# A change to a kernel

A Trainium2 kernel in Tile. Each change is traced through the code before it is run; then its result is given, and at the end why.

## The inputs

From the reference program:

~~~python
D_MODEL = 1024
BATCH = 1
SEQ = 2048
DEPTH = 1
CONV_WIDTH = D_MODEL
CONV_KERNEL = 31
HEAD_DIM = 64
N_Q_HEADS = 16
N_KV_HEADS = 4
GROUP = N_Q_HEADS // N_KV_HEADS
ATTN_WIDTH = N_Q_HEADS * HEAD_DIM
KV_WIDTH = N_KV_HEADS * HEAD_DIM
WINDOW = 128
BLOCK = 128
ROPE_THETA = 10000.0
RMS_EPS = 1e-5
LN_EPS = 1e-5
N_BRANCHES = 2
SECTION_WIDTHS = (
    2 * CONV_WIDTH,
    CONV_WIDTH,
    ATTN_WIDTH,
    KV_WIDTH,
    KV_WIDTH,
    ATTN_WIDTH,
    N_BRANCHES * D_MODEL,
)
SPLIT_POINTS = tuple(int(v) for v in np.cumsum(SECTION_WIDTHS)[:-1])
IN_WIDTH = sum(SECTION_WIDTHS)
kernel_name = "hybrid_conformer_conv_swa_sink_gated_block"
_drawn_inputs = setup_inputs
def setup_inputs(seed: int = 0) -> dict:
    key = jax.random.key(seed)
    ks = jax.random.split(key, 13)
    f32 = jnp.float32
    x = jax.random.normal(ks[0], (BATCH, SEQ, D_MODEL), f32)
    norm_g = 1.0 + 0.02 * jax.random.normal(ks[1], (DEPTH, D_MODEL), f32)
    w_in = jax.random.normal(ks[2], (DEPTH, D_MODEL, IN_WIDTH), f32) * D_MODEL ** -0.5
    conv_dw_w = jax.random.normal(ks[3], (DEPTH, CONV_KERNEL, CONV_WIDTH), f32) * CONV_KERNEL ** -0.5
    conv_dw_b = 0.02 * jax.random.normal(ks[4], (DEPTH, CONV_WIDTH), f32)
    conv_ln_g = 1.0 + 0.02 * jax.random.normal(ks[5], (DEPTH, CONV_WIDTH), f32)
    conv_ln_b = 0.02 * jax.random.normal(ks[6], (DEPTH, CONV_WIDTH), f32)
    w_conv_out = jax.random.normal(ks[7], (DEPTH, CONV_WIDTH, D_MODEL), f32) * CONV_WIDTH ** -0.5
    attn_sinks = 0.5 * jax.random.normal(ks[8], (DEPTH, N_Q_HEADS), f32)
    w_attn_out = jax.random.normal(ks[9], (DEPTH, ATTN_WIDTH, D_MODEL), f32) * ATTN_WIDTH ** -0.5
    w_out = jax.random.normal(ks[10], (DEPTH, D_MODEL, D_MODEL), f32) * D_MODEL ** -0.5
    final_norm_g = 1.0 + 0.02 * jax.random.normal(ks[11], (D_MODEL,), f32)
    return {"x": x, "norm_g": norm_g, "w_in": w_in, "conv_dw_w": conv_dw_w,
            "conv_dw_b": conv_dw_b, "conv_ln_g": conv_ln_g, "conv_ln_b": conv_ln_b,
            "w_conv_out": w_conv_out, "attn_sinks": attn_sinks, "w_attn_out": w_attn_out,
            "w_out": w_out, "final_norm_g": final_norm_g}
def setup_inputs(seed=0):
    import zlib
    import numpy as np
    out = dict(_drawn_inputs(seed))
    spreads = {}
    factors = {'norm_g': 8.0,
     'conv_dw_b': 25.215,
     'conv_ln_g': 108.55,
     'conv_ln_b': 106.38,
     'attn_sinks': 200.0,
     'final_norm_g': 22.616}
    for name, (base, spread) in spreads.items():
        noise = np.random.default_rng([zlib.crc32(name.encode()), seed]).standard_normal(out[name].shape)
        drawn = base * np.exp(spread * noise) if base else spread * noise
        out[name] = __import__('jax').numpy.asarray(drawn.astype(out[name].dtype))
    for name, factor in factors.items():
        out[name] = (out[name] * factor).astype(out[name].dtype)
    return out
~~~

## The kernel

This version passes the check below. Parts that the changes do not touch are left out, as marked.

~~~python
from collections import deque
from contextlib import ExitStack
from itertools import cycle
import numpy as np
import concourse.bass as bass
import concourse.tile as tile
from concourse import mybir
from concourse._compat import with_exitstack
from concourse.masks import make_identity
F32 = mybir.dt.float32
F32R = mybir.dt.float32r
I32 = mybir.dt.int32
# ... lines 13 to 15 left out
P = 128
S = 2048
D = 1024
KC = D // P
T = 1024
NSWEEP = S // T
NB = T // P
TH = 512
TAPS = 31
HALO = TAPS - 1
HD = 64
NH = 16
NKV = 4
# ... lines 29 to 48 stand in the diff
    slots = ctx.enter_context(tc.tile_pool(name="slots", bufs=1))
    stage = ctx.enter_context(tc.tile_pool(name="stage", bufs=3))
    work = ctx.enter_context(tc.tile_pool(name="work", bufs=2))
    mm_ps = ctx.enter_context(tc.tile_pool(name="mm_ps", bufs=3, space=bass.MemoryType.PSUM))
    tp_ps = ctx.enter_context(tc.tile_pool(name="tp_ps", bufs=3, space=bass.MemoryType.PSUM))
# ... lines 54 to 62 stand in the diff
    H = [f"h{i}" for i in range(16)]
    A = [f"a{i}" for i in range(16)]
    C = [f"c{i}" for i in range(8)]
    WIDE = set(C) | {"a14", "a15", "h14", "h15"}
    def slot(tag, shape, dt, name):
        n = int(np.prod(shape[1:]))
        full = HALO + T + 2 if tag in WIDE else 1024
        t = slots.tile([P, full], dt, tag=tag, name=name)
        v = t[:, 0:n]
        if len(shape) == 3:
            v = v.rearrange("p (a b) -> p a b", b=shape[2])
        elif len(shape) == 4:
            v = v.rearrange("p (a b c) -> p a b c", b=shape[2], c=shape[3])
# ... lines 76 to 81 stand in the diff
            r0 = (4 * half + j) * P
            xs.append(slot(A[8 + 4 * half + j], [P, D], F32, f"xf{half}_{j}"))
            nc.sync.dma_start(out=xs[-1], in_=x2[r0:r0 + P, :])
        return xs
    x_first = load_first(0)
    ident_r = const.tile([P, P], F32R, name="ident_r")
    ident = f(ident_r)
    ident_0 = slot(A[1], [P, P], F32, "ident_0")
    make_identity(nc, ident_0)
    dve.tensor_copy(out=ident_r, in_=ident_0)
    ones_0 = slot(A[2], [P, P], F32, "ones_0")
    dve.memset(ones_0, 1.0 / D)
    ones = const.tile([P, P], F32R, name="ones")
    dve.tensor_copy(out=ones, in_=ones_0)
    causal = const.tile([P, P], F32, name="causal")
    dve.memset(causal, 1.0)
    pool.affine_select(out=causal, in_=causal, pattern=[[-1, P]], compare_op=ALU.is_ge, fill=0.0,
                       base=0, channel_multiplier=1)
    causal_i = causal.bitcast(I32).unsqueeze(1).broadcast_to([P, GQ, P])
    eps = const.tile([P, 2], F32, name="eps_t")
    dve.memset(eps, EPS)
    act.activation(out=eps[:, 1:2], in_=eps[:, 0:1], func=AF.Sqrt)
    eps = eps[:, 0:1]
    sink_bc = const.tile([P, NH], F32, name="sink_bc")
# ... lines 106 to 122 stand in the diff
    def cbias(c):
        return par[:, c, TAPS + 1:TAPS + 2]
    def lng(c):
        return par[:, c, TAPS + 2:TAPS + 3]
    def lnb(c):
        return par[:, c, TAPS + 3:TAPS + 4]
    glu_halo = const.tile([P, KC, HALO], F32, name="glu_halo")
# ... lines 130 to 137 stand in the diff
        bg = deque()
        soon = deque()
        bg_t = 0.0
        every = 2.0
        def spend(self, us):
            self.t += us
            if self.soon:
                self.soon.popleft()()
            while True:
                if self.bg and self.bg_t <= self.t:
                    self.bg.popleft()()
                    self.bg_t += self.every
# ... lines 150 to 156 stand in the diff
                        self.step(c[1], c[2])
                        break
                else:
                    return
        def step(self, chain, ok):
            got = next(chain, None)
            if got is not None:
                self.t += got[0]
# ... lines 165 to 170 stand in the diff
        def finish(self):
            self.finish_bg()
            while self.late:
                self.t = max(self.t, min(c[0] for c in self.late))
                self.spend(0.1)
        def run(self, items):
            held = None
            for item in items:
                item[0]()
                if held is not None:
                    for us in held[1]():
                        self.spend(us)
                held = item
            for us in held[1]():
                self.spend(us)
            self.finish()
    line = Line()
    def split_lo(out_, full, hi, eng):
        eng.tensor_tensor(out=out_, in0=full, in1=f(hi), op=ALU.subtract)
    def load_w(src, name):
        parts = []
        for kh in range(2):
            raw = stage.tile([P, 4, P], F32, tag="raw", name=f"raw_{name}{kh}")
            nc.sync.dma_start(out=raw, in_=src[:, 4 * kh:4 * kh + 4, :])
            hi = stage.tile([P, 4, P], F32R, tag="whi", name=f"whi_{name}{kh}")
            lo = stage.tile([P, 4, P], F32R, tag="wlo", name=f"wlo_{name}{kh}")
            act.copy(hi, raw)
# ... lines 198 to 209 stand in the diff
                    r = rhs(k, half)
                    for i, (a, b) in enumerate(((whi, r[:, 0, :]), (whi, r[:, 1, :]), (wlo, r[:, 0, :]))):
                        pe.matmul(out=ps, lhsT=a, rhs=b, start=(k == 0 and i == 0),
                                  stop=(k == KC - 1 and i == 2))
# ... lines 214 to 220 stand in the diff
    def make_tiles(tags, half, name):
        return [slot(tags[half * 8 + k], [P, 2, TH], F32R, f"{name}{half}_{k}") for k in range(KC)]
    raw_tags = cycle(("raw", "whi", "wlo"))
    def raw_tile(name):
        return stage.tile([P, TH], F32, tag=next(raw_tags), name=name)
    def build_h(s, b, tiles):
        r0 = s * T + b * P
        xt, ss = [], work.tile([P, 2], F32, tag="ss", name=f"ss{s}_{b}")
        for i in range(2):
            xh = raw_tile(f"x{s}_{b}_{i}")
            nc.sync.dma_start(out=xh, in_=x2[r0:r0 + P, i * TH:(i + 1) * TH])
            act.activation(out=t2k(f"sq{s}_{b}_{i}"), in_=xh, func=AF.Square,
                           accum_out=ss[:, i:i + 1])
            xt.append(xh)
        rs = work.tile([P, 2], F32, tag="rs", name=f"rs{s}_{b}")
        dve.tensor_tensor(out=rs[:, 0:1], in0=ss[:, 0:1], in1=ss[:, 1:2], op=ALU.add)
        act.activation(out=rs[:, 1:2], in_=rs[:, 0:1], func=AF.Sqrt, bias=eps, scale=1.0 / D)
        dve.reciprocal(out=rs[:, 0:1], in_=rs[:, 1:2])
        for i in range(2):
            dve.tensor_scalar(out=xt[i], in0=xt[i], scalar1=rs[:, 0:1], scalar2=None, op0=ALU.mult)
        yield 0.0, 8.0
        for i in range(2):
            tp = tp_ps.tile([P, 4, P], F32, tag="tp", name=f"tpx{s}_{b}_{i}")
# ... lines 244 to 248 left out
            c0 = (b % 4) * P
# ... lines 250 to 257 left out
    def build_h_first(half, xs):
        ss = work.tile([P, 2, 4], F32, tag="ss0", name=f"ssf{half}")
        for j in range(4):
            xt = xs[j]
            sq = slot(C[j], [P, D], F32, f"sqf{half}_{j}")
            act.activation(out=sq, in_=xt, func=AF.Square, accum_out=ss[:, 0, j:j + 1])
            act.activation(out=ss[:, 1, j:j + 1], in_=ss[:, 0, j:j + 1], func=AF.Sqrt, bias=eps,
                           scale=1.0 / D)
            dve.reciprocal(out=ss[:, 0, j:j + 1], in_=ss[:, 1, j:j + 1])
            dve.tensor_scalar(out=xt, in0=xt, scalar1=ss[:, 0, j:j + 1], scalar2=None, op0=ALU.mult)
        yield 0.0, 6.0
        if half == 1:
            ht[1] = make_tiles(h_tags[0], 1, "hT0_")
        for k in range(KC):
            tp = tp_ps.tile([P, 4, P], F32, tag="tp", name=f"tpf{half}_{k}")
            for j in range(4):
                pe.transpose(out=tp[:, j, :], in_=xs[j][:, k * P:(k + 1) * P], identity=ident)
            d = ht[half][k].rearrange("p a (j t) -> p a j t", t=P)
            act.activation(out=d[:, 0], in_=tp, func=AF.Copy, scale=g_norm[:, k, :])
            dve.scalar_tensor_tensor(out=d[:, 1], in0=tp, scalar=g_norm[:, k, :], in1=f(d[:, 0]),
                                     op0=ALU.mult, op1=ALU.subtract)
            yield 0.44, 0.8
# ... lines 280 to 282 left out
    def sweep(s):
        AT, HT = a_tags[s], h_tags[s]
# ... lines 285 to 287 left out
        hT = ht if s == 0 else list(ht)
        def h_rhs(k, half):
# ... lines 290 to 293 left out
        def conv_ops(c):
            ops = []
            def first():
# ... lines 297 to 299 left out
            def nxt(j):
                dve.scalar_tensor_tensor(out=cv[c], in0=glu[c][:, j:j + T], scalar=tap(c, j),
                                         in1=cv[c], op0=ALU.mult, op1=ALU.add)
                if j == TAPS - 1:
                    if not conv_done:
                        pool.tensor_copy(out=csum, in_=cv[c])
                    else:
                        pool.tensor_tensor(out=csum, in0=csum, in1=cv[c], op=ALU.add)
                    conv_done.append(c)
                    if len(conv_done) == KC:
                        line.start(ln_chain())
            ops.append(first)
            for j in range(1, TAPS):
                ops.append(lambda j=j: nxt(j))
            return ops
        def glu_items(c):
            def ev_b(half, ps):
                if half == 0:
                    glu[c] = slot(glu_slot[c], [P, HALO + T], F32, f"glu{s}_{c}")
                    pool.tensor_copy(out=glu[c][:, 0:HALO], in_=glu_halo[:, c, :])
                o = HALO + half * TH
                act.activation(out=glu[c][:, o:o + TH], in_=ps, func=AF.Sigmoid)
            def ev_a(half, ps):
                g = glu[c][:, HALO + half * TH:HALO + (half + 1) * TH]
                dve.tensor_tensor(out=g, in0=ps, in1=g, op=ALU.mult)
                if half == 1:
# ... lines 326 to 458 stand in the diff
            dve.scalar_tensor_tensor(out=ngm, in0=mx, scalar=SCALE, in1=nsink[:, hd], op0=ALU.mult,
                                     op1=ALU.min)
            dve.tensor_tensor(out=dlt, in0=sink_bc[:, hd], in1=ngm, op=ALU.add)
            act.activation(out=es, in_=dlt, func=AF.Exp)
            for h in range(GQ):
                act.activation(out=sb[:, h, :], in_=sb[:, h, :], func=AF.Exp, scale=SCALE,
                               bias=ngm[:, h:h + 1], accum_out=den[:, h:h + 1])
# ... lines 466 to 494 stand in the diff
                vv, pp = seq[i // 2]
                pe.matmul(out=ov, lhsT=vv, rhs=pp[:, i % 2], start=(i == 0), stop=(i == nm - 1))
            ovp = ov.rearrange("p (i r) q -> p i r q", r=2)
            for r, own, other in ((0, slice(0, HD), slice(HD, P)), (1, slice(HD, P), slice(0, HD))):
                act.copy(oT[own], ovp[other, :, r, :])
                dve.tensor_tensor(out=oT[own], in0=ovp[own, :, r, :], in1=oT[own], op=ALU.add)
            nc.sync.dma_start(
# ... lines 502 to 509 stand in the diff
            for half in range(2):
                full = src[:, half * TH:(half + 1) * TH]
                hi, lo = (t2k(f"{name}{p}{s}_{half}", F32R) for p in "hl")
                act.copy(hi, full)
                split_lo(lo, full, hi, dve)
                parts.append((hi, lo))
            return parts
        def ln_stats(parts, name):
            st = sc_ps.tile([P, T], F32, tag="sc", name=f"{name}{s}")
            for half in range(2):
                for i in range(2):
                    pe.matmul(out=st[:, half * TH:(half + 1) * TH], lhsT=ones, rhs=parts[half][i],
                              start=(i == 0), stop=(i == 1))
            return st
        def ln_center(c):
            dve.tensor_tensor(out=cv[c], in0=cv[c], in1=ln["mu"], op=ALU.subtract)
            if c == 0:
                ln["v"] = work.tile([P, T], F32, tag="ln0", name=f"vsum{s}", bufs=1)
# ... lines 528 to 541 left out
        def ln_chain():
            parts = ln_parts(csum, "csum")
            yield 0.0, LN_LAT[0]
            st = ln_stats(parts, "lnmu")
            ln["mu"] = slot(AT[15], [P, T], F32, f"mu{s}")
            act.copy(ln["mu"], st)
            line.every = LN_EVERY
            line.bg.extend([lambda c=c: ln_center(c) for c in range(KC)])
            line.bg.append(lambda: line.start(ln_chain2()))
            yield 4 * MM_US, 0.0
        def ln_chain2():
            parts = ln_parts(ln["v"], "vsum")
            yield 0.0, LN_LAT[1]
            st = ln_stats(parts, "lnvar")
            ln["r"] = slot(AT[14], [P, T], F32, f"rstd{s}")
            act.activation(out=ln["r"], in_=st, func=AF.Sqrt, bias=eps)
            work_ops = [lambda i=i: ln_recip(i) for i in range(4)]
            work_ops += [lambda c=c: ln_apply(c) for c in range(KC)]
            work_ops.append(lambda: ln.update(done=True))
            line.bg.extendleft(reversed(work_ops))
            yield 4 * MM_US, 0.0
        gates = [gate_item("ag", C_AGATE, AF.Silu, e) for e in range(KC)]
        gates += [gate_item("cg", C_CGATE, AF.Silu, e) for e in range(KC)]
# ... lines 565 to 588 stand in the diff
            dve.tensor_tensor(out=g, in0=g, in1=other(), op=ALU.mult)
            put_split(dst, g, dve)
        def a_op(e, h):
            aT[h][e] = slot(AT[8 * h + e], [P, 2, TH], F32R, f"aT{s}_{h}_{e}")
            gated(aT[h][e], "ag", e, h, lambda: load_gate("att", e, h))
        a_ops = [lambda e=e, h=h: a_op(e, h) for h in range(2) for e in range(KC)]
        u_ops = [lambda e=e, h=h: gated(uT[h][e], "cg", e, h, lambda: cv[e][:, h * TH:(h + 1) * TH])
                 for e in range(KC) for h in range(2)]
        def tail_chain(ops):
            line.bg.extend(ops)
# ... lines 599 to 605 stand in the diff
            line.bg.extend(u_ops)
        mp = {}
        def ya_item(e, first):
            def ev(half, ps):
                if half == 0:
# ... lines 611 to 617 stand in the diff
            def first_blocks():
                line.finish()
                start_u()
                yield from blocks()
            return prefetch, first_blocks
        mT = []
        def yc_item(e):
            def ev(half, ps):
                if not mT:
                    mT.extend(make_tiles(AT, h, f"mT{s}_") for h in range(2))
                g = load_gate("mc", e, half)
# ... lines 629 to 637 stand in the diff
        for e in range(KC):
            yield yc_item(e)
        gb = work.tile([P, D], F32, tag="ln0", name=f"gb{s}", bufs=1)
        nc.sync.dma_start(out=gb, in_=fin_g.partition_broadcast(P))
        y, yss = {}, {}
        nxt_h = s + 1 < NSWEEP
        if nxt_h:
            ht[:] = [make_tiles(h_tags[s + 1], 0, f"hT{s + 1}_"), None]
        wo = {}
        def load_wo(n, k):
            raw = raw_tile(f"rawo{s}_{n}_{k}")
            nc.sync.dma_start(out=raw, in_=wout[:, k, n * TH:(n + 1) * TH])
            w = slot(C[k], [P, 2, TH], F32R, f"wo{s}_{n}_{k}")
            act.copy(w[:, 0, :], raw)
            split_lo(w[:, 1, :], raw, w[:, 0, :], dve)
            wo[(n, k)] = w
        def finish_block(n, b, ps):
            r0 = s * T + b * P
            ns = slice(n * TH, (n + 1) * TH)
# ... lines 657 to 666 left out
            for i in range(parts):
                cols = slice(i * D // parts, (i + 1) * D // parts)
# ... lines 669 to 671 left out
        def out_item(n, b):
            r0 = s * T + b * P
            def prefetch():
                if n == 0:
                    y[b] = slot(HT[b], [P, T], F32, f"y{s}_{b}")
                    nc.sync.dma_start(out=y[b], in_=x2[r0:r0 + P, :])
                    yss[b] = work.tile([P, 2], F32, tag="yss", name=f"yss{s}_{b}", bufs=NB)
            def blocks():
                ps = mm_ps.tile([P, TH], F32, tag="mm", name=f"o{s}_{n}_{b}")
                c0 = (b % 4) * P
                for k in range(KC):
                    m, w = mT[b // 4][k], wo[(n, k)]
                    for i, (a, r) in enumerate(((m[:, 0], w[:, 0]), (m[:, 0], w[:, 1]), (m[:, 1], w[:, 0]))):
                        pe.matmul(out=ps, lhsT=a[:, c0:c0 + P], rhs=r, start=(k == 0 and i == 0),
                                  stop=(k == KC - 1 and i == 2))
                    if n == 0 and b == NB - 1:
                        load_wo(1, k)
                    if k == KC - 1:
                        finish_block(n, b, ps)
                    yield 3 * MM_US
                if nxt_h:
                    if n == 0 and b % 2 == 1:
                        line.start(build_h(s + 1, b // 2, ht[0]))
                    if n == 1 and 3 <= b < 7:
                        if b == 3:
                            ht[1] = make_tiles(h_tags[s + 1], 1, f"hT{s + 1}_")
                        line.start(build_h(s + 1, b + 1, ht[1]))
            return prefetch, blocks
        line.soon.extend([lambda k=k: load_wo(0, k) for k in range(KC)])
        for n in range(2):
# ... lines 702 to 724 stand in the diff
    with tile.TileContext(nc) as tc:
        with tc.manual_schedule(engines={nc.tensor.engine}):
            hybrid_block(tc, *args)
    r = _run(nc, [arrays], core_ids=[0])
    return r.results[0]["out_0_dram"]
~~~

## The check

Each version is built for the chip and then run in the instruction-level simulator with its race detector on. The run must end, and the outputs must be finite and agree with the reference within bounds. A version can fail by a data race, a semaphore race, a deadlock, NaN or inf, wrong values, a read of memory that it has not written, or a refusal by the build. The simulator fills memory that was never written with NaN and refuses most reads of bytes that still belong to an earlier tile. Tile gives a tile its slot at its first write; tiles of one tag take their slots in the order in which the code first writes them, while other ready work may be reordered; a deadlock over slots is found when the kernel is built.

## Change 1, to the kernel above

~~~diff
--- before.py
+++ after.py
@@ -29,20 +29,22 @@
 GQ = NH // NKV
 C_GLU_A, C_GLU_B, C_CGATE, C_Q, C_K, C_V, C_AGATE, C_MC, C_MA = (
     0, 1024, 2048, 3072, 4096, 4352, 4608, 5632, 6656)
-QKV = GQ * HD + 2 * HD
+HH = HD // 2
+E_Q, E_K = 3072 // P, 4096 // P
+NR = TAPS + 4
 EPS = 1e-5
 NEG = -1e30
-MM_US = 0.216
+MM_US = 0.2275
 LN_LAT = (9.0, 15.0)
 LN_EVERY = 2.4
-G_EVERY = 3
-G_FIRST = 3
+GLU_AFTER = (0, 6, 12, 17, 22, 27, 32, 37)
 CONV_EVERY = 2.2
-LAT = (10.0, 4.0, 15.0, 7.0)
+ATT_EVERY = 13.4
+LAT = (16.0, 12.0)
 SCALE = HD ** -0.5
 @with_exitstack
-def hybrid_block(ctx: ExitStack, tc: tile.TileContext, x, norm_g, w_in, conv_w, conv_b, ln_g, ln_b,
-                 w_conv, sinks, w_attn, w_out, fin_g, cos_t, sin_t, out):
+def hybrid_block(ctx: ExitStack, tc: tile.TileContext, x, par_d, w_in, w_conv, sinks, w_attn, w_out,
+                 fin_g, rope_t, out):
     nc = tc.nc
     pe, act, dve, pool = nc.tensor, nc.scalar, nc.vector, nc.gpsimd
     const = ctx.enter_context(tc.tile_pool(name="const", bufs=1))
@@ -54,9 +56,6 @@
     sc_ps = ctx.enter_context(tc.tile_pool(name="sc_ps", bufs=1, space=bass.MemoryType.PSUM))
     dram = ctx.enter_context(tc.tile_pool(name="dram", bufs=1, space=bass.MemoryType.DRAM))
     x2, out2 = x[0], out[0]
-    win = w_in[0].rearrange("(k p) e -> p k e", p=P)
-    wconv = w_conv[0].rearrange("(k p) e -> p k e", p=P)
-    wattn = w_attn[0].rearrange("(k p) e -> p k e", p=P)
     wout = w_out[0].rearrange("(k p) e -> p k e", p=P)
     def f(ap):
         return ap.bitcast(F32)
@@ -76,6 +75,10 @@
         return v
     def t2k(name, dt=F32):
         return work.tile([P, TH], dt, tag="t2k", name=name, bufs=5)
+    rot = {}
+    def next_of(key, tags):
+        rot.setdefault(key, cycle(range(len(tags))))
+        return tags[next(rot[key])]
     def load_first(half):
         xs = []
         for j in range(4):
@@ -106,17 +109,8 @@
     nsink = const.tile([P, NH], F32, name="nsink")
     nc.sync.dma_start(out=sink_bc, in_=sinks.partition_broadcast(P).rearrange("p o h -> p (o h)"))
     dve.tensor_scalar(out=nsink, in0=sink_bc, scalar1=-1.0, scalar2=None, op0=ALU.mult)
-    NR = TAPS + 4
-    rows = slot(A[0], [P, D], F32, "rows")
-    nc.sync.dma_start(out=rows[0:TAPS], in_=conv_w[0])
-    for i, r in enumerate((norm_g, conv_b, ln_g, ln_b)):
-        nc.sync.dma_start(out=rows[TAPS + i:TAPS + i + 1], in_=r)
     par = const.tile([P, KC, NR], F32, name="par")
-    tp = tp_ps.tile([P, 512], F32, tag="tp", name="tp_par")
-    for k in range(KC):
-        pe.transpose(out=tp[:, k * NR:(k + 1) * NR], in_=rows[0:NR, k * P:(k + 1) * P],
-                     identity=ident[0:NR, 0:NR])
-    dve.tensor_copy(out=par, in_=tp[:, 0:KC * NR].rearrange("p (k r) -> p k r", r=NR))
+    nc.sync.dma_start(out=par, in_=par_d)
     def tap(c, j):
         return par[:, c, j:j + 1]
     g_norm = par[:, :, TAPS:TAPS + 1]
@@ -130,8 +124,9 @@
     dve.memset(glu_halo, 0.0)
     spill = {n: dram.tile([NSWEEP * KC, P, T], F32, name=f"d_{n}")
              for n in ("att", "ag", "cg", "ma", "mc")}
-    d_kh = dram.tile([NKV, P, 2 * P], F32, name="d_kh")
-    d_vh = dram.tile([NKV, P, 2 * HD], F32, name="d_vh")
+    d_q = dram.tile([2, 2, P, S // P, GQ, P], F32, name="d_q")
+    d_k = dram.tile([2, 2, P, S], F32, name="d_k")
+    v_halo = const.tile([P, NKV, 2, HD], F32R, name="v_halo")
     class Line:
         t = 0.0
         late = []
@@ -150,7 +145,7 @@
                     continue
                 if not self.bg:
                     self.bg_t = max(self.bg_t, self.t)
-                due = [c for c in self.late if c[0] <= self.t]
+                due = sorted((c for c in self.late if c[0] <= self.t), key=lambda c: c[0])
                 for c in due:
                     if c[2]():
                         self.late.remove(c)
@@ -165,6 +160,8 @@
                 self.late.append((self.t + got[1], chain, ok))
         def start(self, chain, ok=lambda: True):
             self.step(chain, ok)
+        def after(self, us, chain):
+            self.late.append((self.t + us, chain, lambda: True))
         def finish_bg(self):
             while self.bg:
                 self.bg.popleft()()
@@ -198,12 +195,12 @@
             split_lo(lo, raw, hi, pool)
             parts.append((hi, lo))
         return lambda k: (parts[k // 4][0][:, k % 4, :], parts[k // 4][1][:, k % 4, :])
-    def project(src, rhs, name, evac):
+    def project(src, rhs, name, evac, halves=(0, 1)):
         got = {}
         def prefetch():
             got["w"] = load_w(src, name)
         def blocks():
-            for half in range(2):
+            for half in halves:
                 ps = mm_ps.tile([P, TH], F32, tag="mm", name=f"mm_{name}{half}")
                 for k in range(KC):
                     whi, wlo = got["w"](k)
@@ -214,7 +211,9 @@
                     if k == KC - 1:
                         evac(half, ps)
                     yield 3 * MM_US
-        return prefetch, blocks
+        def by_halves():
+            return [project(src, rhs, f"{name}{h}", evac, (h,)) for h in range(2)]
+        return prefetch, blocks, by_halves
     def put_split(dst, src32, lo_eng):
         act.copy(dst[:, 0, :], src32)
         split_lo(dst[:, 1, :], src32, dst[:, 0, :], lo_eng)
@@ -326,133 +325,119 @@
                     if s + 1 < NSWEEP:
                         pool.tensor_copy(out=glu_halo[:, c, :], in_=glu[c][:, T:T + HALO])
                     line.bg.extend(conv_ops(c))
-            return [project(win[:, :, C_GLU_B + c * P:C_GLU_B + (c + 1) * P], h_rhs, f"gb{s}_{c}", ev_b),
-                    project(win[:, :, C_GLU_A + c * P:C_GLU_A + (c + 1) * P], h_rhs, f"ga{s}_{c}", ev_a)]
+            return [project(w_in[C_GLU_B // P + c], h_rhs, f"gb{s}_{c}", ev_b),
+                    project(w_in[C_GLU_A // P + c], h_rhs, f"ga{s}_{c}", ev_a)]
         def gate_item(kind, col, func, e):
             def ev(half, ps):
                 g = t2k(f"{kind}{s}_{e}_{half}")
                 act.activation(out=g, in_=ps, func=func)
                 nc.sync.dma_start(out=spill[kind][s * KC + e, :, half * TH:(half + 1) * TH], in_=g)
-            return project(win[:, :, col + e * P:col + (e + 1) * P], h_rhs, f"{kind}{s}_{e}", ev)
+            return project(w_in[col // P + e], h_rhs, f"{kind}{s}_{e}", ev)
         def load_gate(kind, e, half):
             g = t2k(f"l{kind}{s}_{e}_{half}")
             nc.sync.dma_start(out=g, in_=spill[kind][s * KC + e, :, half * TH:(half + 1) * TH])
             return g
-        wq, kt, vt = {}, {}, {}
-        def load_qkv(g):
-            tiles, wq[g] = {}, []
-            def load(k):
-                kp, j = divmod(k, 2)
-                if j == 0:
-                    tiles["hi"] = slot(AT[2 * kp], [P, 2, QKV], F32R, f"wqh{s}_{g}_{kp}")
-                    tiles["lo"] = slot(AT[2 * kp + 1], [P, 2, QKV], F32R, f"wql{s}_{g}_{kp}")
-                hi, lo = tiles["hi"][:, j, :], tiles["lo"][:, j, :]
-                if s == g == 0:
-                    raw = slot(H[8 + k], [P, QKV], F32, f"rawq{s}_{g}_{k}")
-                else:
-                    raw = stage.tile([P, QKV], F32, tag="raw", name=f"rawq{s}_{g}_{k}")
-                nc.sync.dma_start(out=raw[:, 0:GQ * HD],
-                                  in_=win[:, k, C_Q + g * GQ * HD:C_Q + (g + 1) * GQ * HD])
-                kv = win[:, k, C_K:C_K + 2 * NKV * HD].rearrange("p (a b) -> p a b", a=2)
-                nc.sync.dma_start(out=raw[:, GQ * HD:QKV].rearrange("p (a b) -> p a b", a=2),
-                                  in_=kv[:, :, g * HD:(g + 1) * HD])
-                act.copy(hi, raw)
-                split_lo(lo, raw, hi, pool)
-                wq[g].append((hi, lo))
-            return [lambda k=k: load(k) for k in range(KC)]
-        done = {}
-        def unit_item(g, b):
-            got = {}
-            def prefetch():
-                blk = s * NB + b
-                cs = work.tile([P, 2, HD], F32, tag="cs", name=f"cs{s}_{g}_{b}", bufs=2)
-                nc.sync.dma_start(out=cs[:, 0, :], in_=cos_t[blk * P:(blk + 1) * P, :])
-                nc.sync.dma_start(out=cs[:, 1, :], in_=sin_t[blk * P:(blk + 1) * P, :])
-                got["cs"] = cs
-            def blocks():
-                ps = mm_ps.tile([P, TH], F32, tag="mm", name=f"qkv{s}_{g}_{b}")
-                c0 = (b % 4) * P
-                for k in range(KC):
-                    hk = hT[b // 4][k]
-                    whi, wlo = wq[g][k]
-                    for i, (a, w) in enumerate(((hk[:, 0], whi), (hk[:, 0], wlo), (hk[:, 1], whi))):
-                        pe.matmul(out=ps[:, 0:QKV], lhsT=a[:, c0:c0 + P], rhs=w,
-                                  start=(k == 0 and i == 0), stop=(k == KC - 1 and i == 2))
-                    if k == KC - 1:
-                        n = g * NB + b
-                        done[n] = 0
-                        line.start(attention(g, b, got["cs"], ps),
-                                   lambda: n == 0 or done[n - 1] > min(done[n] + 1, 4))
-                    yield 3 * MM_US * QKV / TH
-            return prefetch, blocks
-        def attention(g, b, cs, ps):
+        cs = {}
+        def load_rope():
+            for half in range(2):
+                cs[half] = slot(AT[11 + half], [P, 2, TH], F32, f"cs{s}_{half}")
+                t0 = s * T + half * TH
+                nc.sync.dma_start(out=cs[half], in_=rope_t[:, :, t0:t0 + TH])
+        def rope_items(name, e, store):
+            first = {}
+            def ev_a(half, ps):
+                t = first[half] = slot(AT[4 + half], [P, 2, TH], F32, f"ra{s}_{name}_{half}")
+                dve.tensor_tensor(out=t[:, 0, :], in0=ps, in1=cs[half][:, 0, :], op=ALU.mult)
+                dve.tensor_tensor(out=t[:, 1, :], in0=ps, in1=cs[half][:, 1, :], op=ALU.mult)
+            def ev_b(half, ps):
+                a = first[half]
+                b = slot(AT[6], [P, 2, TH], F32, f"rb{s}_{name}_{half}")
+                dve.tensor_tensor(out=b[:, 1, :], in0=ps, in1=cs[half][:, 1, :], op=ALU.mult)
+                dve.tensor_tensor(out=b[:, 0, :], in0=ps, in1=cs[half][:, 0, :], op=ALU.mult)
+                pool.tensor_tensor(out=a[:, 0, :], in0=a[:, 0, :], in1=b[:, 1, :], op=ALU.subtract)
+                pool.tensor_tensor(out=a[:, 1, :], in0=a[:, 1, :], in1=b[:, 0, :], op=ALU.add)
+                for i in range(2):
+                    hl = slot(next_of("hl", AT[7:11]), [P, 2, TH], F32R, f"hl{s}_{name}_{half}_{i}")
+                    put_split(hl, a[:, i, :], dve)
+                    store(i, half, f(hl))
+            return [project(w_in[e], h_rhs, f"{name}a{s}", ev_a),
+                    project(w_in[e + 1], h_rhs, f"{name}b{s}", ev_b)]
+        def store_k(i, half, hl):
+            t0 = s * T + half * TH
+            nc.sync.dma_start(out=d_k[:, i, :, t0:t0 + TH].rearrange("a p t -> p a t"), in_=hl)
+        def store_q(r):
+            def store(i, half, hl):
+                b0 = s * NB + 4 * half
+                for a in range(2):
+                    nc.sync.dma_start(out=d_q[a, i, :, b0:b0 + 4, r, :],
+                                      in_=hl[:, a, :].rearrange("p (b t) -> p b t", t=P))
+            return store
+        vt = {}
+        def v_item(i):
+            def chain(half, vs):
+                yield 0.0, 3.0
+                tp = tp_ps.tile([P, 4, P], F32, tag="tp", name=f"tpv{s}_{i}_{half}")
+                for j in range(4):
+                    pe.transpose(out=tp[:, j, :], in_=vs[:, j * P:(j + 1) * P], identity=ident)
+                for j in range(2):
+                    bp = 2 * half + j
+                    if i == 0:
+                        vt[bp] = slot(AT[bp], [P, 2, NKV, 2 * HD], F32R, f"vt{s}_{bp}")
+                    src = tp[:, 2 * j:2 * j + 2, :].rearrange("p b (g d) -> p b g d", d=HD)
+                    hi, lo = (vt[bp][:, :, 2 * i:2 * i + 2, a * HD:(a + 1) * HD] for a in range(2))
+                    act.copy(hi, src)
+                    split_lo(lo, src, hi, dve)
+                yield 0.44, 0.0
+            def ev(half, ps):
+                vs = t2k(f"vs{s}_{i}_{half}")
+                act.copy(vs, ps)
+                line.start(chain(half, vs))
+            return project(w_in[C_V // P + i], h_rhs, f"v{i}{s}", ev)
+        def v_of(g, b):
+            if b < 0:
+                return v_halo[:, g]
+            return vt[b // 2][:, b % 2, g, :]
+        done, qk = {}, {}
+        def load_qk(n):
+            if n >= NKV * NB:
+                return
+            g, b = divmod(n, NB)
+            blk = s * NB + b
+            t = slot(next_of("qk", AT[11:14]), [P, 2, 4 * P], F32R, f"qk{s}_{n}")
+            q, k = t[:, 0, :].rearrange("p (r t) -> p r t", t=P), t[:, 1, :].rearrange("p (a t) -> p a t", a=2)
+            qk[n] = (q, k)
+            fs = slice(g * HH, (g + 1) * HH)
+            for i in range(4):
+                nc.sync.dma_start(out=f(q[i * HH:(i + 1) * HH]), in_=d_q[i // 2, i % 2, fs, blk, :, :])
+            k0 = max(blk - 1, 0) * P
+            nk = (blk + 1) * P - k0
+            for i in range(4):
+                nc.sync.dma_start(out=f(k[i * HH:(i + 1) * HH, :, 2 * P - nk:]),
+                                  in_=d_k[:, i % 2, fs, k0:k0 + nk].rearrange("a p t -> p a t"))
+        def attention(n):
+            g, b = divmod(n, NB)
             u = f"{s}_{g}_{b}"
-            n = g * NB + b
             blk = s * NB + b
-            cur = b % 2
             first = blk == 0
-            nqk = GQ + 1
-            pv = ps[:, 0:nqk * HD].rearrange("p (h d) -> p h d", d=HD)
-            ra = t2k(f"ra{u}")[:, 0:nqk * HD].rearrange("p (h d) -> p h d", d=HD)
-            rb = t2k(f"rb{u}")[:, 0:nqk * HD].rearrange("p (h d) -> p h d", d=HD)
-            hh = HD // 2
-            dve.tensor_tensor(out=ra, in0=pv, in1=cs[:, 0:1, :].broadcast_to([P, nqk, HD]), op=ALU.mult)
-            pw = pv.rearrange("p h (a d) -> p h a d", d=hh)
-            dve.tensor_tensor(out=rb.rearrange("p h (a d) -> p h a d", d=hh), in0=pw[:, :, ::-1, :],
-                              in1=cs[:, 1:2, :].rearrange("p o (a d) -> p o a d", d=hh).broadcast_to(
-                                  [P, nqk, 2, hh]), op=ALU.mult)
-            v = work.tile([P, 2, HD], F32R, tag="vn", name=f"vn{u}", bufs=4)
-            vt[(g, b)] = v
-            vps = ps[:, nqk * HD:QKV]
-            act.copy(v[:, 0, :], vps)
-            split_lo(v[:, 1, :], vps, v[:, 0, :], dve)
-            pool.tensor_tensor(out=ra, in0=ra, in1=rb, op=ALU.add)
-            sq = slot(AT[8 + cur], [P, 1024], F32R, f"sq{u}")
-            qhl = sq[:, 0:512].rearrange("p (h a d) -> p h a d", a=2, d=HD)
-            khl = sq[:, 512:768].rearrange("p (a r d) -> p a r d", a=2, d=HD)
-            kr = ra[:, GQ:GQ + 1, :].broadcast_to([P, 2, HD])
-            act.copy(qhl[:, :, 0, :], ra[:, 0:GQ, :])
-            act.copy(khl[:, 0], kr)
-            split_lo(qhl[:, :, 1, :], ra[:, 0:GQ, :], qhl[:, :, 0, :], dve)
-            split_lo(khl[:, 1], kr, khl[:, 0], dve)
-            done[n] = 1
-            yield 0.0, LAT[0]
-            if b == 0:
-                kt[g] = work.tile([P, 2, 2, P], F32R, tag="kT", name=f"kT{s}_{g}", bufs=1)
-                if s > 0:
-                    nc.sync.dma_start(out=f(kt[g][:, :, 1, :]), in_=d_kh[g].rearrange("p (a b) -> p a b", b=P))
-            tq = tp_ps.tile([P, GQ, P], F32R, tag="tp", name=f"tq{u}")
-            for h in range(GQ):
-                pe.transpose(out=tq[:, h, :], in_=sq[:, h * P:(h + 1) * P], identity=ident_r)
-            tk = tp_ps.tile([P, GQ, P], F32R, tag="tp", name=f"tk{u}")
-            for i in range(2):
-                pe.transpose(out=tk[:, i, :], in_=sq[:, 512 + i * P:512 + (i + 1) * P], identity=ident_r)
-            qT = work.tile([P, GQ, P], F32R, tag="qT", name=f"qT{u}")
-            kT = kt[g]
-            act.copy(qT, f(tq))
-            dve.tensor_copy(out=kT[:, :, cur, :], in_=f(tk[:, 0:2, :]))
-            if b == NB - 1 and s + 1 < NSWEEP:
-                nc.sync.dma_start(out=d_kh[g].rearrange("p (a b) -> p a b", b=P), in_=f(kT[:, :, cur, :]))
-                nc.sync.dma_start(out=d_vh[g].rearrange("p (a b) -> p a b", b=HD), in_=f(v))
-            done[n] = 2
-            yield 0.34, LAT[1]
+            q, k = qk.pop(n)
+            load_qk(n + 1)
             sc = sc_ps.tile([P, GQ, 2, P], F32, tag="sc", name=f"sc{u}")
             for h in range(GQ):
                 for j in range(2):
                     if first:
-                        o, r = sc[:, h, cur, :], kT[:, j, cur, :]
+                        o, r = sc[:, h, 1, :], k[:, j, P:]
                     else:
-                        o, r = sc[:, h], kT[:, j]
-                    pe.matmul(out=o, lhsT=qT[:, h, :], rhs=r, start=(j == 0), stop=(j == 1))
-            ss = slot(AT[10 + cur], [P, 1024], F32, f"ss{u}")
+                        o, r = sc[:, h], k[:, j]
+                    pe.matmul(out=o, lhsT=q[:, h, :], rhs=r, start=(j == 0), stop=(j == 1))
+            ss = slot(next_of("ss", AT[4:7]), [P, 1024], F32, f"ss{u}")
             sb = ss[:, 0:512].rearrange("p (h q) -> p h q", q=P)
             oT = ss[:, 512:768].rearrange("p (a q) -> p a q", q=P)
             if first:
                 pool.memset(sb, NEG)
             else:
-                act.copy(sb, sc[:, :, 1 - cur, :])
-            dve.copy_predicated(out=sb, mask=causal_i, data=sc[:, :, cur, :])
-            st = work.tile([P, 6, GQ], F32, tag="st", name=f"st{u}")
+                act.copy(sb, sc[:, :, 0, :])
+            dve.copy_predicated(out=sb, mask=causal_i, data=sc[:, :, 1, :])
+            st = work.tile([P, 6, GQ], F32, tag="st", name=f"st{u}", bufs=3)
             mx, ngm, es, den, rinv, dlt = (st[:, i, :] for i in range(6))
             hd = slice(g * GQ, (g + 1) * GQ)
             dve.tensor_reduce(out=mx, in_=sb, axis=AX.X, op=ALU.max, negate=True)
@@ -466,29 +451,24 @@
             dve.tensor_tensor(out=den, in0=den, in1=es, op=ALU.add)
             dve.reciprocal(out=rinv, in_=den)
             pool.tensor_tensor(out=sb, in0=sb, in1=rinv.unsqueeze(2).broadcast_to([P, GQ, P]), op=ALU.mult)
-            done[n] = 3
-            yield 0.87, LAT[2]
-            if b == 0 and s > 0:
-                vt[(g, -1)] = work.tile([P, 2, HD], F32R, tag="vnh", name=f"vnh{s}_{g}", bufs=1)
-                nc.sync.dma_start(out=f(vt[(g, -1)]), in_=d_vh[g].rearrange("p (a b) -> p a b", b=HD))
+            yield 0.96, LAT[0]
             tpp = tp_ps.tile([P, GQ, P], F32, tag="tp", name=f"tpp{u}")
             for h in range(GQ):
                 pe.transpose(out=tpp[:, h, :], in_=sb[:, h, :], identity=ident)
-            pt = slot(AT[12], [P, 2, GQ, P], F32R, f"pt{u}")
+            pt = slot(next_of("pt", AT[7:9]), [P, 2, GQ, P], F32R, f"pt{u}")
             act.copy(pt[:, 0], tpp)
             split_lo(pt[:, 1], tpp, pt[:, 0], dve)
             if first:
-                seq = [(v, pt)]
+                seq = [(v_of(g, b), pt)]
             else:
-                pc = slot(AT[13], [P, 2, GQ, P], F32R, f"pc{u}")
+                pc = slot(next_of("pc", AT[9:11]), [P, 2, GQ, P], F32R, f"pc{u}")
                 for i in range(2):
                     pool.affine_select(out=pc[:, i], in_=f(pt[:, i]), pattern=[[0, GQ], [1, P]],
                                        compare_op=ALU.is_ge, fill=0.0, base=0, channel_multiplier=-1)
                     pool.affine_select(out=pt[:, i], in_=f(pt[:, i]), pattern=[[0, GQ], [-1, P]],
                                        compare_op=ALU.is_gt, fill=0.0, base=0, channel_multiplier=1)
-                seq = [(v, pc), (vt[(g, b - 1)], pt)]
-            done[n] = 4
-            yield 0.44, LAT[3]
+                seq = [(v_of(g, b), pc), (v_of(g, b - 1), pt)]
+            yield 0.44, LAT[1]
             ov = tp_ps.tile([P, GQ, P], F32, tag="tp", name=f"ov{u}")
             nm = 2 * len(seq)
             for i in range(nm):
@@ -502,8 +482,15 @@
                 out=spill["att"][s * KC + 2 * g:s * KC + 2 * g + 2, :, b * P:(b + 1) * P].rearrange(
                     "c p q -> p c q"),
                 in_=oT)
-            done[n] = 6
+            done[n] = True
+            if n == NKV * NB - 1 and s + 1 < NSWEEP:
+                pool.tensor_copy(out=v_halo, in_=f(vt[NB // 2 - 1][:, 1]).rearrange(
+                    "p g (a d) -> p g a d", d=HD))
             yield nm * MM_US, 0.0
+        def start_attention():
+            load_qk(0)
+            for n in range(NKV * NB):
+                line.after(8.0 + n * ATT_EVERY, attention(n))
         ln = {}
         def ln_parts(src, name):
             parts = []
@@ -565,24 +552,29 @@
         gates += [gate_item("ma", C_MA, AF.Sigmoid, e) for e in range(KC)]
         gates += [gate_item("mc", C_MC, AF.Sigmoid, e) for e in range(KC)]
         line.every = CONV_EVERY
-        nglu = 0
-        for i in range(NKV * NB):
-            g, b = divmod(i, NB)
-            if b == 0:
-                todo = load_qkv(g)
-                if i == 0 and s == 0:
-                    for load in todo:
-                        load()
-                    line.start(build_h_first(1, load_first(1)))
-                else:
-                    line.soon.extend(todo)
-                    yield gates.pop(0)
-            yield unit_item(g, b)
-            if i >= G_EVERY * nglu + G_FIRST and nglu < KC:
-                yield from glu_items(nglu)
-                nglu += 1
-            elif i > 2:
-                yield gates.pop(0)
+        others = rope_items("k", E_K, store_k) + [v_item(i) for i in range(2)]
+        for r in range(GQ):
+            others += rope_items(f"q{r}_", E_Q + 2 * r, store_q(r))
+        nqkv = len(others)
+        others += gates
+        glu_after = list(GLU_AFTER)
+        load_rope()
+        if s == 0:
+            early = glu_items(0) + others[:1]
+            line.start(build_h_first(1, load_first(1)))
+            for half in range(2):
+                for item in early:
+                    yield item[2]()[half]
+            glu_after.pop(0)
+        for i, item in enumerate(others):
+            if glu_after and i == glu_after[0]:
+                glu_after.pop(0)
+                items = glu_items(KC - 1 - len(glu_after))
+                yield from items
+            if s or i:
+                yield item
+            if i == nqkv:
+                start_attention()
         aT, uT = [[None] * KC, [None] * KC], []
         def gated(dst, kind, e, half, other):
             g = load_gate(kind, e, half)
@@ -599,7 +591,7 @@
             return
             yield
         def start_tail():
-            line.late.append((line.t, tail_chain(a_ops[:14]), lambda: done[NKV * NB - 1] == 6))
+            line.late.append((line.t, tail_chain(a_ops[:14]), lambda: NKV * NB - 1 in done))
             line.late.append((line.t, tail_chain(a_ops[14:]), lambda: "done" in ln))
         def start_u():
             uT.extend(make_tiles(HT, h, f"uT{s}_") for h in range(2))
@@ -611,7 +603,7 @@
                     mp[e] = slot(C[e], [P, T], F32, f"mp{s}_{e}")
                 g = load_gate("ma", e, half)
                 dve.tensor_tensor(out=mp[e][:, half * TH:(half + 1) * TH], in0=ps, in1=g, op=ALU.mult)
-            prefetch, blocks = project(wattn[:, :, e * P:(e + 1) * P], lambda k, half: aT[half][k],
+            prefetch, blocks, _ = project(w_attn[e], lambda k, half: aT[half][k],
                                        f"ya{s}_{e}", ev)
             if not first:
                 return prefetch, blocks
@@ -629,9 +621,8 @@
                 dve.tensor_tensor(out=g, in0=ps, in1=g, op=ALU.mult)
                 pool.tensor_tensor(out=g, in0=g, in1=mp[e][:, half * TH:(half + 1) * TH], op=ALU.add)
                 put_split(mT[half][e], g, dve)
-            return project(wconv[:, :, e * P:(e + 1) * P], lambda k, half: uT[half][k], f"yc{s}_{e}", ev)
+            return project(w_conv[e], lambda k, half: uT[half][k], f"yc{s}_{e}", ev)
         start_tail()
-        yield from gates
         yield ya_item(0, True)
         for e in range(1, KC):
             yield ya_item(e, False)
@@ -702,23 +693,43 @@
             for b in range(NB):
                 yield out_item(n, b)
     line.run(program())
-_INS = ["x", "norm_g", "w_in", "conv_dw_w", "conv_dw_b", "conv_ln_g", "conv_ln_b", "w_conv_out",
-        "attn_sinks", "w_attn_out", "w_out", "final_norm_g"]
+def tiles_of(w, cols):
+    return np.ascontiguousarray(w[:, cols].reshape(KC, P, -1, P).transpose(2, 1, 0, 3))
+def columns():
+    cols = np.arange(7680)
+    half = np.arange(HH)
+    q = [C_Q + (g * GQ + r) * HD + i * HH + half for r in range(GQ) for i in range(2) for g in range(NKV)]
+    k = [C_K + g * HD + i * HH + half for i in range(2) for g in range(NKV)]
+    cols[C_Q:C_K], cols[C_K:C_V] = np.concatenate(q), np.concatenate(k)
+    return cols
 def rope_tables():
     inv = (10000.0 ** (-np.arange(0, HD, 2, dtype=np.float32) / np.float32(HD)).astype(np.float64))
     inv = inv.astype(np.float32)
     ang = (np.arange(S, dtype=np.float32)[:, None] * inv[None, :]).astype(np.float32)
     c = np.cos(ang.astype(np.float64)).astype(np.float32)
     n = np.sin(ang.astype(np.float64)).astype(np.float32)
-    return np.ascontiguousarray(np.concatenate([c, c], 1)), np.ascontiguousarray(np.concatenate([-n, n], 1))
+    return np.ascontiguousarray(np.tile(np.stack([c.T, n.T], 1), (NKV, 1, 1)))
 def kernel(**inputs):
     import concourse.bacc as _bacc
     from concourse.bass_utils import run_bass_kernel_spmd as _run
     nc = _bacc.Bacc("TRN2", target_bir_lowering=False, num_devices=1)
+    a = {n: np.asarray(v) for n, v in inputs.items()}
+    rows = np.concatenate([a["conv_dw_w"][0], a["norm_g"], a["conv_dw_b"], a["conv_ln_g"], a["conv_ln_b"]])
+    allc = np.arange(D)
+    given = [
+        ("x", a["x"]),
+        ("par", rows.reshape(NR, KC, P).transpose(2, 1, 0)),
+        ("w_in", tiles_of(a["w_in"][0], columns())),
+        ("w_conv_out", tiles_of(a["w_conv_out"][0], allc)),
+        ("attn_sinks", a["attn_sinks"]),
+        ("w_attn_out", tiles_of(a["w_attn_out"][0], allc)),
+        ("w_out", a["w_out"]),
+        ("final_norm_g", a["final_norm_g"]),
+        ("rope", rope_tables()),
+    ]
     arrays, args = {}, []
-    cos_t, sin_t = rope_tables()
-    given = [(n, np.ascontiguousarray(inputs[n])) for n in _INS] + [("cos", cos_t), ("sin", sin_t)]
     for name, a in given:
+        a = np.ascontiguousarray(a)
         arrays[f"in_{name}_dram"] = a
         args.append(nc.dram_tensor(f"in_{name}_dram", a.shape, F32, kind="ExternalInput").ap())
     args.append(nc.dram_tensor("out_0_dram", (1, S, D), F32, kind="ExternalOutput").ap())
~~~

### Trace

1. The hunks in order.
- Constants: `QKV`, `G_*` and the old `LAT` go; `HH`=32, `E_Q`=24, `E_K`=32, `NR`=35, `GLU_AFTER`, `ATT_EVERY` and a two-value `LAT` come.
- Signature: the host passes `par_d`, pre-tiled weights and `rope_t`.
- `next_of` rotates tags; `par` is now one DMA.
- DRAM `d_q`, `d_k` and SBUF `v_halo` replace `d_kh`, `d_vh`.
- `Line`: due chains are sorted, and `after` is new.
- `project` takes `halves` and returns a third member, `by_halves`.
- `load_qkv`/`unit_item` give way to `load_rope`, `rope_items`, `v_item`, `load_qk` and a new `attention`. They use AT[0..3] (vt), AT[4..6] (ra, rb, ss), AT[7..10] (hl, pt, pc) and AT[11..13] (cs, qk).
- The sweep's item order is rewritten, with `load_rope()` and then `load_first(1)` in sweep 0.
- The tail condition, the `ya`/`yc` sources and the host tables change.

2. Parameters and weights. `rows.reshape(NR, KC, P).transpose(2, 1, 0)` is [128, 8, 35], which equals `par`'s shape, and the row order is 31 taps, norm, bias, ln g, ln b. That matches `g_norm` at index TAPS and `cbias` at TAPS+1. `tiles_of` gives [E/128, P, KC, 128], and `load_w` slices `src[:, 4 * kh:4 * kh + 4, :]` into [128, 4, 128]. This closes.

3. Column permutation. Is the q block of 1024 ordered as `rope_items` expects? The order is r, i, g, then 32 dims. Each 128-column tile is one (r, i) with 4 groups of 32, and `E_Q + 2 * r` and `e + 1` are halves i=0 and i=1. K has the same form at tiles 32 and 33. The rope table is [32, 2, 2048] tiled four times on axis 0, hence [128, 2, 2048], and `rope_t[:, :, t0:t0 + TH]` fits [P, 2, 512]. The rotation: a0 = x1·cos − x2·sin and a1 = x1·sin + x2·cos. Correct.

4. Engine legality of the rope code. `ev_a` and `ev_b` read `ps` on VectorE with one PSUM input and one SBUF input, within the Trainium skill's limit of one PSUM tensor input. The Pool adds take only SBUF tiles (`a`, `b`). Closed.

5. The three-member return of `project`. `run` uses `item[0]` and `held[1]()`. `ya_item` unpacks `prefetch, blocks, _`, and `item[2]()[half]` gives a project with one half in `halves`. Closed.

6. The start of sweep 0. Order of first writes as the code runs:
- Before the sweep, `x_first = load_first(0)` writes tags `A[8 + 4 * half + j]` for half 0: a8, a9, a10, a11.
- In the sweep, `load_rope()` comes first: `cs[half] = slot(AT[11 + half], ...)` followed by its DMA. cs[0] takes AT[11] and cs[1] takes AT[12].
- Then `line.start(build_h_first(1, load_first(1)))`: half 1 writes a12, a13, a14, a15.
The question is whether AT[12] is a12 in sweep 0. If so, the order in that tag is cs0_1 and then xf1_0.

7. The tag lists. `AT, HT = a_tags[s], h_tags[s]` is printed, but the definition of these lists is left out. Printed lines narrow it.
- `build_h_first` does `ht[1] = make_tiles(h_tags[0], 1, "hT0_")`, taking `tags[8 + k]`, while `xs[j]` is read through k=7. If h_tags[0] were A, hT0_1_4 would need a12 before xf1_0's last transpose, so the starting kernel would lock.
- The old path also stages `rawq` in `H[8 + k]` for s == g == 0, just ahead of that second half of hT.
- The only other 16-entry list is A, and `WIDE` names a14, a15, h14 and h15.
So h_tags[0] is H and a_tags[0] is A. A permuted list is conceivable but nothing printed suggests one.

8. The lifetimes in a12. `slots` has `bufs=1`, so the tag has one slot. cs0_1 gets it at the rope DMA. xf1_0's first write must wait until every accessor of cs0_1 is finished.
- Readers of cs0_1: `dve.tensor_tensor(out=t[:, 0, :], in0=ps, in1=cs[half][:, 0, :], op=ALU.mult)` with half=1, for k and then all four q pairs, in `ev_a` and `ev_b`.
- The first of them is in `early`: half 0 of gb, ga and the k item, then half 1 of the same three.
- `ps` for half 1 comes from matmuls whose rhs is `rhs(k, half)`, that is `h_rhs`. Its body is left out, but it is the activation operand, and `hT = ht if s == 0` keeps the shared list in which `ht[1]` is filled later.
- `ht[1][k]` is written only from `tp`, and `pe.transpose(out=tp[:, j, :], in_=xs[j][:, k * P:(k + 1) * P], ...)` with j=0 reads xf1_0.

9. The cycle. xf1_0's DMA waits for the release of cs0_1. That release waits for VectorE's rope products of half 1, which wait for the half-1 matmuls. The matmuls wait for hT0_1, which waits for the transposes of xf1_0. Could reordering break it? Tiles of one tag are first written in code order, so xf1_0 cannot precede cs0_1. Every other link is true data. No schedule frees it, and the builder meets it when it allocates slots.

10. Does cs[0] in a11 have the same fault? The earlier tile there is xf0_3, read only by `build_h_first(0, ...)`, and half 0 of hT needs nothing from cs. Only half 1 closes a loop.
The old code used AT[12] only for `pt`, after the half-1 inputs were done, so this overlap is new.

11. Sweep 1 takes no `load_first`, so its cs tiles do not meet an xf tile.

12. Attention tags. `load_qk(0)` starts at i == `nqkv` = 12, after the last q item, and its a11..a13 tiles follow cs in code order. vt stays in AT[0..3], and ss rotates over AT[4..6] after ra/rb. pt has two tags and pc two. Each follows earlier users whose readers come earlier in the code.
In the first block, K columns 0 to 127 are unwritten, and `r = k[:, j, P:]` avoids them. `v_halo` is read only where b < 0 and not `first`, so in sweep 1, after the copy at n = 31. Closed.

13. PSUM in the new score loop: `sc` gives each head 256 fp32, two heads per bank. Each head's j=0/j=1 pair finishes before the next head's `start`, and the Trainium skill's PSUM page says a first matmul clears bits and not data, so the earlier head's finished scores remain.

14. Weighing. The numerics and operands traced hold. The one fault is the a12 order: `load_rope()` ahead of `load_first(1)` puts a tile whose readers need the second half of x in front of the first quarter of that half. It is certain on every schedule if AT is A in sweep 0, as the printed lines imply. The forecast is a deadlock over a slot, found by the build.

Verdict before the run: it deadlocks (chance of passing: 5 in 100).

### Result

The version deadlocked.

~~~text
DeadlockException: Deadlock detected!
Tile glu0_6_5056 (needed by I-5057, InstTensorCopy from kernel.py::318) is waiting for a slot of tag 'c7' of pool 'slots' (bufs=1); all of that tag's slots are held by glu0_0_289.
Tile xf1_0_211 (needed by I-212, InstDMACopy from kernel.py::87) is waiting for a slot of tag 'a12' of pool 'slots' (bufs=1); all of that tag's slots are held by cs0_1_209.
Tile glu0_4_3327 (needed by I-3328, InstTensorCopy from kernel.py::318) is waiting for a slot of tag 'a14' of pool 'slots' (bufs=1); all of that tag's slots are held by xf1_2_215.
Tile glu0_5_4195 (needed by I-4196, InstTensorCopy from kernel.py::318) is waiting for a slot of tag 'a15' of pool 'slots' (bufs=1); all of that tag's slots are held by xf1_3_217.
Tile raw_ga0_010_434 (needed by I-435, InstDMACopy from kernel.py::191) is waiting for a slot of tag 'raw' of pool 'stage' (bufs=3); all of that tag's slots are held by raw_gb0_010_366, raw_gb0_011_372, raw_ka001_298.
Tile whi_ka001_300 (needed by I-302, InstTensorCopy from kernel.py::194) is waiting for a slot of tag 'whi' of pool 'stage' (bufs=3); all of that tag's slots are held by whi_ga0_000_254, whi_ga0_001_260, whi_ka000_294.
If the tiles on a line above must be live at the same time, raise bufs= for their tag or give some of them another tag.
  line 736, in kernel: with tile.TileContext(nc) as tc:
~~~

## Trying a fix

Steps 8 and 9 found it: the message's second line has `xf1_0_211` waiting for `a12`, held by `cs0_1_209`. `load_rope()` ahead of `load_first(1)` set it off. The repair must reverse those first writes; moving the call does so without another tag or more space.

~~~diff
--- before.py
+++ after.py
@@ -559,8 +559,9 @@
         others += gates
         glu_after = list(GLU_AFTER)
-        load_rope()
         if s == 0:
             early = glu_items(0) + others[:1]
             line.start(build_h_first(1, load_first(1)))
+        load_rope()
+        if s == 0:
             for half in range(2):
                 for item in early:
~~~

`xf1_0` now takes `a12` first, and its transposes need nothing from `cs0_1`, so the rope tile follows their release. Half 0 of the three early items gives 24 spends; the second chain's eight transpose steps fit by about the 23rd, ahead of half 1. That margin is narrow. Sweep 1 keeps its order. The remaining risk is a fault in the new attention that the deadlock hid; the traced slots and shapes make passing likely. Chance of passing: 80 in 100.

The patched version passed the check.

The pass confirms that taking xf1_0 before cs0_1 in a12 breaks the cycle, and that behind it stood no second fault that the check finds; the patched version was not run on a chip. The patch cures the fault and keeps the change. It gives up the early load of cs0_1, which now waits for the transposes of xf1_0. The spend count behind the margin that the forecast calls narrow was reckoned by hand, without lines 280 to 282, which are left out, and the pass does not test it separately. The line on `xf1_0_211` is the third line of the message, the second of those that name a tile. The repair need not reverse the first writes, as the forecast says it must: another tag for `cs0_1` or a second slot, where space allows, would break the cycle too.

## Why change 1 failed

The rule that decides the case comes from the check's text: tiles of one tag are first written in the order in which the code writes them. With `bufs=1`, the earlier tile's last reader must therefore not depend on the later one. Before the change no rope tile stood in `AT[12]`, and the tag's later users came after the second half of x had been transposed.

On a chip. The build stops while the instructions are being ordered, so no program exists and nothing reaches a chip.

The trace in hindsight. The forecast was right, and by the real cause. Steps 6, 8 and 9 decided it. One statement is false, in step 10: "The old code used AT[12] only for `pt`". `aT[h][e] = slot(AT[8 * h + e], ...)` takes `AT[12]` at h=1, e=4, and `make_tiles(AT, h, f"mT{s}_")` takes it at half 1, k=4. Both come later, so the finding stands. Step 7 inferred the tag lists because the definitions of `a_tags` and `h_tags` are not printed, and step 8 took `h_rhs` without its body; the result settles that `AT[12]` is a12 in sweep 0. Step 14 named no second fault, and the patched version passed.

To carry over. When a change adds or moves a tile in a single-slot tag, list that tag's tiles in the order the code first writes them, and check that no use of an earlier tile depends on data written into a later one.
